# A change to a kernel

A Trainium2 kernel in raw Bass. Each change is traced through the code before it is run; then its result is given, and at the end why.

## The inputs

From the reference program:

~~~python
D_MODEL = 1024
BATCH = 1
SEQ = 256
DEPTH = 1
DEC_BATCH = 8
DEC_SEQ = 4
PAST_LEN = 2048
PAGE_SIZE = 128
D_MIX = D_MODEL
W_RWKV = D_MIX // 2
N_R = 64
H_R = W_RWKV // N_R
LORA_W = D_MODEL // 16
LORA_A = D_MODEL // 16
LORA_G = D_MODEL // 8
R_PROJ = 3 * W_RWKV + LORA_W + LORA_A + LORA_G
GN_EPS = 64e-5
W_GDN = D_MIX - W_RWKV
D_G = 128
H_G = W_GDN // D_G
GDN_CONV_DIM = 3 * W_GDN
CONV_W = 4
G_PROJ = GDN_CONV_DIM + W_GDN + 2 * H_G
P_TOT = R_PROJ + G_PROJ
GDN_CHUNK = 64
N_MEM = 256
H_X = 4
D_X = D_MODEL // H_X
N_EXPERTS = 32
TOP_K = 4
D_FF = D_MODEL
SWIGLU_LIMIT = 7.0
SWIGLU_ALPHA = 1.702
MOE_BLOCK = 128
RMS_EPS = 1e-6
kernel_name = 'hymba_rwkv7_gdn_memx_moe_step'
F32 = jnp.float32
~~~

The reference program's inputs, by name, type and shape:

~~~text
x_prompt: float32 [1, 256, 1024]
x_sample: float32 [8, 4, 1024]
mem_prompt: float32 [1, 256, 1024]
state_rwkv: float32 [1, 8, 8, 64, 64]
state_rwkv_shift: float32 [1, 8, 1792]
state_gdn: float32 [1, 8, 4, 128, 128]
state_gdn_conv: float32 [1, 8, 3, 1536]
cache_mem_k: float32 [1, 8, 256, 4, 256]
cache_mem_v: float32 [1, 8, 256, 4, 256]
norm_mix: float32 [1, 1024]
w_in: float32 [1, 1024, 3848]
mu_shift: float32 [1, 1792]
w0: float32 [1, 512]
w2_decay: float32 [1, 64, 512]
a0: float32 [1, 512]
a2_iclr: float32 [1, 64, 512]
g2_gate: float32 [1, 128, 512]
k_k: float32 [1, 512]
k_a: float32 [1, 512]
r_k: float32 [1, 8, 64]
lnx_w: float32 [1, 512]
lnx_b: float32 [1, 512]
conv_w: float32 [1, 4, 1536]
a_log: float32 [1, 4]
dt_bias: float32 [1, 4]
gdn_norm_w: float32 [1, 128]
w_out: float32 [1, 1024, 1024]
norm_cross: float32 [1, 1024]
norm_mem: float32 [1, 1024]
wq_x: float32 [1, 1024, 1024]
wk_x: float32 [1, 1024, 1024]
wv_x: float32 [1, 1024, 1024]
wo_x: float32 [1, 1024, 1024]
norm_ffn: float32 [1, 1024]
router_w: float32 [1, 1024, 32]
router_b: float32 [1, 32]
w1_e: float32 [1, 32, 1024, 2048]
b1_e: float32 [1, 32, 2048]
w2_e: float32 [1, 32, 1024, 1024]
b2_e: float32 [1, 32, 1024]
final_norm: float32 [1024]
~~~

## The kernel

This version passes the check below. Parts that the changes do not touch are left out, as marked.

~~~python
from contextlib import ExitStack
import concourse.bass as bass
from concourse import mybir
F32 = mybir.dt.float32
I32 = mybir.dt.int32
ALU = mybir.AluOpType
ACT = mybir.ActivationFunctionType
AXX = mybir.AxisListType.X
P = 128
D = 1024
KC = D // P
TP, NB, TS = 256, 8, 4
# ... lines 13 to 18 left out
R_PROJ = 3 * HR * NR + 256
# ... lines 20 to 30 left out
HX, DX = 4, 256
NE, TOPK = 32, 4
# ... lines 33 to 40 left out
        self.sem, self.n = sem, 0
# ... lines 42 to 61 left out
def build(nc, a, out):
    DEAD.clear()
    outer = ExitStack()
    with outer:
        def sb(st, name, shape, dt=F32, side="left"):
            return st.enter_context(nc.sbuf_tensor(name, shape, dt, side=side))
        ps = outer.enter_context(nc.psum_tensor("ps", [P, 8, 512], F32))
        ident = sb(outer, "ident", [P, P])
        ones = sb(outer, "ones", [P, P])
        x = sb(outer, "x", [P, 3, D])
# ... lines 72 to 81 left out
class Ahead:
    def __init__(self, nc, a, outer, sb):
        self.nc, self.a, self.outer, self.sb = nc, a, outer, sb
    def start(self):
        sem = semaphores(self.nc, self.outer, "ah")
# ... lines 87 to 89 left out
        self.wa = self.sb(self.outer, "wa", [P, KC, D], side="right")
# ... lines 91 to 99 left out
    def more(self):
        self.wb = self.sb(self.outer, "wb", [P, KC, D], side="right")
    def experts(self):
        self.wc, self.wd = (self.sb(self.outer, n, [P, HK, 2 * D], side="right") for n in ("wc1", "wd1"))
        self.w2 = self.sb(self.outer, "w2", [P, 2, HK, D], side="right")
        self.rw = self.big[:, 2304:2304 + KC * NE].rearrange("p (c e) -> p c e", c=KC)
        self.rb = self.big[:, 3542:3542 + NE]
# ... lines 107 to 109 left out
    def first_experts(self, sp):
# ... lines 111 to 115 left out
        for h in range(2):
            sp.dma_start(self.w2[:, h].unsqueeze(1), self.w2_d[h][:, 0:1]).then_inc(self.w2_in[h], 16)
        for h, w in enumerate((self.wc, self.wd)):
            sp.dma_start(w[:, :, :].unsqueeze(1), self.w1_d[h][:, 1:2]).then_inc(self.w1_in1[h], 16)
# ... lines 120 to 183 left out
def kv_views(kvb):
    return (kvb[:, 0:KC * NM].rearrange("p (n m) -> p n m", n=KC),
            kvb[:, KC * NM:KC * NM + 2 * D].rearrange("p (i n) -> p i n", i=2))
# ... lines 187 to 191 left out
        self.kind, self.i, self.group, self.at, self.n = kind, i, group, at, n
def pieces():
    cols, seq = [], []
    def group(c0, tiles):
        n = sum(min(P, w) for _, _, w in tiles)
        at = 0
# ... lines 198 to 200 left out
        cols.append((c0, n))
# ... lines 202 to 209 left out
def front(nc, a, out, sb, ps, ident, ones, x, g8, eps, m):
    with ExitStack() as st:
        sem = semaphores(nc, st, "in")
# ... lines 213 to 220 left out
        row = rc[0:1 + NB, 0:R_PROJ]
        prev, cvr, shr = rc[0:NS, 0:R_PROJ], rc[0:NB * NJ, 0:CONV], rc[NB * NJ:NS, 0:R_PROJ]
        h_tm = m.kvb[:, 0:3 * D].rearrange("p (i d) -> p i d", i=3)
        memx = rc[:, 0:2 * D].rearrange("p (i d) -> p i d", i=2)
# ... lines 225 to 244 left out
        def load_w(eng, g):
            c0, n = cols[g]
            eng.dma_start(wst[g % NG][:, :, 0:n], w_view[:, :, c0:c0 + n]).then_inc(w_in[g % NG], 16)
# ... lines 248 to 259 left out
        first = sb(st, "first", [P, 2, P])
# ... lines 261 to 285 left out
        with nc.Block() as block:
            @block.sync
            def _(sp):
# ... lines 289 to 321 left out
                sp.dma_start(out[3][0], row[0:1, :]).then_inc(stored, 16)
                sp.dma_start(out[9][0], row[1:1 + NB, :]).then_inc(stored, 16)
# ... lines 324 to 386 left out
            def _(pe):
# ... lines 388 to 528 left out
                def spread_norms(g):
# ... lines 530 to 532 left out
                    for i in range(HG):
                        r = slice(NS * i, NS * i + NS)
                        ins = nc.tensor.matmul(ps[:, 1 + i, 0:WV], first[r, g, :], nrm[r, g, 0:WV], start=True, stop=True,
# ... lines 536 to 586 left out
            def _(act):
# ... lines 588 to 622 left out
                for i, (_, n) in enumerate(TILES):
# ... lines 624 to 627 left out
                    nc.scalar.activation(stat[:n, i, 1:2], stat[:n, i, 0:1], ACT.Sqrt, bias=eps[:n, 0:1],
                                         scale=1.0 / D).then_inc(x_root, 1)
# ... lines 630 to 635 left out
                for t in range(len(seq)):
# ... lines 637 to 656 left out
                    elif t == 8:
# ... lines 658 to 661 left out
                        for i in range(2):
                            nc.scalar.activation(stat[:, i, 1:2], stat[:, i, 0:1], ACT.Sqrt, bias=eps[:, 0:1],
                                                 scale=1.0 / D).then_inc(mem_root, 1)
# ... lines 665 to 708 left out
                    elif t == 22:
# ... lines 710 to 712 left out
                        for i, b in enumerate((1, 2, 4, 5)):
                            n = min(512, R_PROJ - 512 * i)
                            ins = nc.scalar.copy(row[:, 512 * i:512 * i + n], ps[:1 + NB, b, 0:n])
# ... lines 716 to 741 left out
            def _(dve):
# ... lines 743 to 807 left out
                nc.vector.tensor_reduce(once[:, :], ident[:].rearrange("p (j t) -> p t j", j=4), AXX, ALU.add)
                d.step(dve, nc.vector.memset(sc[:, :, :], 0.0))
                nc.vector.tensor_copy(first[:, 0, :], over(once[:, 0], P))
                nc.vector.tensor_scalar(first[:, 1, :], over(once[:, 0], P), DG ** -0.5, None, ALU.mult)
# ... lines 812 to 863 left out
                nc.vector.tensor_reduce(m.bmask[:], bm4[:, :, :].rearrange("p m b -> p b m"), AXX, ALU.add)
# ... lines 865 to 940 left out
def over(ap, n, at=1):
    v = ap.unsqueeze(at)
    shape = list(v.shape)
    shape[at] = n
    return v.broadcast_to(shape)
class Inversion:
    def __init__(self, nc, ps, ident, m, sem, flats, own, mb, gmx, tinv, tinvg):
# ... lines 948 to 951 left out
        at = [mb[:, 0:U, 0, :], mb[:, U:2 * U, 0, :], gd]
        tr = [tinv[:, 0:U, :], tinv[:, U:2 * U, :], tg]
        gd_ok, cut, init, c_ok, tg_ok = sem("gd"), sem("cut"), sem("init"), sem("c_ok"), sem("tg_ok")
# ... lines 955 to 958 left out
        row = (2, 0, 1)
        steps = [(lv, g) for lv in range(1, LV) for g in row]
        order = [(kind, lv, g) for lv in range(1, LV) for kind in "XZ" for g in row]
# ... lines 962 to 968 left out
        def begin_cuts(pool, mb_ok, rows_done):
            for k, (lv, g) in enumerate(steps):
# ... lines 971 to 979 left out
                nc.gpsimd.tensor_tensor(ct[g], at[g], over(m.lv64[:, lv, :], U), ALU.mult).then_inc(c_ok, 1)
        def turn(g):
            nc.vector.transpose(tt[g], tr[g]).then_inc(t_ok[g], 1)
        def starts(dve):
            for g in range(NGR + 2):
                if g < NGR:
                    if g == 2:
                        dve.wait_ge(gd_ok, 2)
                    nc.vector.tensor_tensor(tr[g], at[g], over(m.lv64[:, 0, :], U), ALU.mult).then_inc(cut, 1)
                if 1 <= g <= NGR:
                    dve.wait_ge(cut, g)
                    nc.vector.tensor_tensor(tr[g - 1], over(m.id64[:, :], U), tr[g - 1], ALU.subtract).then_inc(init, 1)
# ... lines 992 to 1062 left out
        self.nc, self.ident, self.ps, self.hTm, self.kT, self.vtm = nc, ident, ps, hTm, kT, vtm
# ... lines 1064 to 1112 left out
def sample_step(nc, a, out, sb, ps, ident, ones, m):
    with ExitStack() as st:
        sem = semaphores(nc, st, "sa")
# ... lines 1116 to 1152 left out
        with nc.Block() as block:
# ... lines 1154 to 1172 left out
            def _(pool):
# ... lines 1174 to 1179 left out
                nc.gpsimd.tensor_tensor(sct[:, :, :], ati[:, :, :], over(m.lvl[:, 1, :], 3), ALU.mult).then_inc(ct_ok, 1)
# ... lines 1181 to 1303 left out
            def _(dve):
# ... lines 1305 to 1307 left out
                for q, dst in enumerate((mb, mk)):
                    dve.wait_ge(mm, q + 1)
                    nc.vector.tensor_tensor(dst[:, :, :, :].rearrange("p q j t -> p q (j t)"),
                                            ps[:, q, :].rearrange("p (q n) -> p q n", q=2),
                                            over(m.tr4[:, :, :].rearrange("p j t -> p (j t)"), 2), ALU.mult).then_inc(tm_ok, 1)
# ... lines 1313 to 1326 left out
                dch.step(dve, nc.vector.tensor_tensor(tinv[:, :, :], ati[:, :, :], over(m.lvl[:, 0, :], 3), ALU.mult))
                nc.vector.tensor_tensor(tinv[:, :, :], over(ident[:], 3), tinv[:, :, :], ALU.subtract).then_inc(in_ok, 1)
# ... lines 1329 to 1342 left out
                nc.vector.tensor_tensor(vm[:, :, :, :], over(vc, NB, 2), over(over(m.bmask[:, :], NR, 2), 2),
# ... lines 1344 to 1359 left out
                nc.vector.tensor_tensor(um[:, :, :, :], over(un[:, :, :], NB, 2), over(over(m.bmask[:, :], NR, 2), 2),
                                        ALU.mult).then_inc(um_ok, 1)
                dve.wait_ge(ug_ok, 1)
                nc.vector.tensor_tensor(ugm[:, :, :], over(ug[:, :], NB), over(m.bmask[:, :], DG, 2),
                                        ALU.mult).then_inc(ugm_ok, 1)
                for h in range(2):
                    nc.vector.tensor_tensor(sst[:, h], sst[:, h], over(m.glb[:, NB * h:NB * h + NB], DG, 2), ALU.mult)
# ... lines 1367 to 1377 left out
                nc.vector.tensor_tensor(mst[:, :, :, :], mst[:, :, :, :], over(m.plast[:, :, NCR:], NR, 3),
# ... lines 1379 to 1416 left out
def prompt_chunks(nc, out, sb, ps, ident, ones, m):
    with ExitStack() as st:
        sem = semaphores(nc, st, "pc")
# ... lines 1420 to 1439 left out
        order = ([("kt", 0), ("kt", 1), ("vt", 0), ("vt", 1)] + [("mb", c) for c in range(2)]
                 + [("row", 0), ("row", 1)] + [("gm", i, h) for i in range(2) for h in range(2)]
# ... lines 1442 to 1456 left out
        def products(pe):
            for i, q in enumerate(order):
# ... lines 1459 to 1465 left out
                if q[0] == "row":
# ... lines 1467 to 1500 left out
        def mask_products(dve):
            for q in by_dve:
                dve.wait_ge(pe_done, order.index(q) + 1)
                b = ps[:, bank[q], :]
                if q[0] == "row":
# ... lines 1506 to 1510 left out
                elif q[0] == "gm":
                    if q[1:] == (0, 0):
# ... lines 1513 to 1516 left out
                        dch.step(dve, nc.vector.tensor_tensor(dtm[:, :, 1, :], dt[:, :, :],
                                                              over(m.tri[:], NG), ALU.mult))
# ... lines 1519 to 1522 left out
                else:
                    u = PAIRS * q[1]
                    dst = mb if q[0] == "mb" else mk
                    nc.vector.tensor_tensor(dst[:, u:u + PAIRS], b.rearrange("p (u j t) -> p u j t", u=PAIRS, j=2),
                                            over(m.tr64h[:, :, :], PAIRS), ALU.mult).then_inc(v_done, 1)
# ... lines 1528 to 1622 left out
        with nc.Block() as block:
# ... lines 1624 to 1630 left out
            def _(pool):
                spread_rows(pool)
                inv.begin_cuts(pool, [(v_done, 1 + by_dve.index(("mb", 2 * g + 1))) for g in range(2)],
                               (pe_done, 1 + order.index(("row", 1))))
# ... lines 1635 to 1700 left out
            def _(dve):
# ... lines 1702 to 1705 left out
                for c in range(NCR):
# ... lines 1707 to 1724 left out
                    nc.vector.tensor_tensor(new, new, over(m.plast[:, :, c], NR, 2),
# ... lines 1726 to 1742 left out
def read_out(nc, out, sb, ps, ident, eps, m, ahead):
    with ExitStack() as st:
        sem = semaphores(nc, st, "ro")
# ... lines 1746 to 1754 left out
        with nc.Block() as block:
# ... lines 1756 to 1781 left out
            def _(dve):
                d.step(dve, nc.vector.tensor_reduce(mom[:, 0, :], y[:, :, :], AXX, ALU.add))
                d.step(dve, nc.vector.tensor_scalar(mom[:, 0, :], mom[:, 0, :], 1.0 / NR, None, ALU.mult))
                d.step(dve, nc.vector.tensor_tensor(y[:, :, :], y[:, :, :], over(mom[:, 0, :], NR, 2), ALU.subtract))
                d.step(dve, nc.vector.tensor_tensor(sqr, y[:, :, :], y[:, :, :], ALU.mult))
                nc.vector.tensor_reduce(mom[:, 1, :], sqr, AXX, ALU.add).then_inc(v_ok, 1)
                dve.wait_ge(v_ok, 1)
                d.step(dve, nc.vector.tensor_tensor(sqg, g[:, :, :], g[:, :, :], ALU.mult))
                nc.vector.tensor_reduce(mom[:, 3, 0:9], sqg, AXX, ALU.add).then_inc(v_ok, 1)
# ... lines 1791 to 1793 left out
                nc.vector.tensor_tensor(y[:, 0:16, :], y[:, 0:16, :], over(mom[:, 2, 0:16], NR, 2), ALU.mult).then_inc(
                    spread, 1)
                for q in range(4):
                    r, h = slice(NS * q, NS * q + NS), q % 2
                    ins = nc.vector.tensor_tensor(ye[r, :, 64 * h:64 * h + 64], y[r, 16:18, :],
                                                  over(mom[r, 2, 16:18], NR, 2), ALU.mult)
# ... lines 1800 to 1802 left out
                nc.vector.tensor_tensor(g[:, :, :], g[:, :, :], over(mom[:, 3, 0:9], DG, 2), ALU.mult).then_inc(gok, 1)
# ... lines 1804 to 1811 left out
                for p in range(PAIRS):
                    for h in range(2):
                        r = slice(64 * h, 64 * h + 64)
                        c0 = P * (p // 2) + 64 * (p % 2) + NS * h
                        ins = scaled(r, p, slice(TP, T), ps[r, 4, c0:c0 + NS])
# ... lines 1817 to 1849 left out
def attention(nc, a, out, ahead, sb, ps, ident, ones, x, g8, stat, eps, m):
    with ExitStack() as st:
        sem = semaphores(nc, st, "at")
        oT = ahead.oT = sb(ahead.outer, "oT", [P, KC, T])
        with ExitStack() as s0:
# ... lines 1855 to 1864 left out
            with ExitStack() as s1:
# ... lines 1866 to 1877 left out
                with nc.Block() as block:
# ... lines 1879 to 1948 left out
                    def _(act):
                        def square(k, i):
                            n = TILES[i][1]
                            nc.scalar.activation(junk[:n, D * (k % 2):D * (k % 2) + D], x[:n, i, :], ACT.Square,
# ... lines 1953 to 1971 left out
                        nc.scalar.activation(rstd[:, 2:3], ps[:, 7, 0:1], ACT.Sqrt, bias=eps[:, 0:1],
                                             scale=1.0 / D).then_inc(root_ok, 1)
                        act.wait_ge(sq_ok, 3)
                        nc.scalar.activation(rstd[:, 0:2], stat[:, 0:2, 0], ACT.Sqrt, bias=eps[:, 0:1],
                                             scale=1.0 / D).then_inc(root_ok, 1)
# ... lines 1977 to 1980 left out
                    def _(dve):
                        nc.vector.tensor_copy(rep4[:, :, :], over(ident[:NS, :NS], 4)).then_inc(rep_ok, 1)
# ... lines 1983 to 1986 left out
                        def keep(i, cs, done):
# ... lines 1988 to 1990 left out
                            nc.vector.tensor_tensor(hT[:, 0:cs, t0:t0 + n], src.rearrange("p (c t) -> p c t", c=cs),
                                                    over(g8[:, 1, 0:cs], n, 2), ALU.mult).then_inc(done, 1)
# ... lines 1993 to 2009 left out
def attend(nc, sb, ps, ident, qT, kT, v, oT, rstd, hT, qm, cache):
    with ExitStack() as st:
        sem = semaphores(nc, st, "ax")
# ... lines 2013 to 2027 left out
        with nc.Block() as block:
# ... lines 2029 to 2040 left out
            def _(pe):
# ... lines 2042 to 2091 left out
                for h in range(HX):
                    pe.wait_ge(t_ok, h + 1)
                    for dc in range(2):
                        for mt in range(2):
                            c0 = DX * h + P * dc
                            ins = nc.tensor.matmul(ps[:, out_bank[h], TP * dc:TP * dc + TP], v[:, mt, c0:c0 + P],
# ... lines 2098 to 2126 left out
            def _(dve):
                def largest(h):
                    dve.wait_ge(s_done, h + 1)
                    ch.step(dve, nc.vector.tensor_reduce(mx[:, 0, 2 * h:2 * h + 2],
                                                         ps[:, h, :].rearrange("p (i m) -> p i m", i=2), AXX, ALU.max,
# ... lines 2132 to 2134 left out
                def divide(h):
                    dve.wait_ge(e_ok, 2 * h + 2)
                    ch.step(dve, nc.vector.reciprocal(mx[:, 2, 2 * h:2 * h + 2], mx[:, 1, 2 * h:2 * h + 2]))
                    nc.vector.tensor_tensor(pr[:, 2 * h:2 * h + 2, :], pr[:, 2 * h:2 * h + 2, :],
                                            over(mx[:, 2, 2 * h:2 * h + 2], NM, 2), ALU.mult).then_inc(n_ok, 1)
# ... lines 2140 to 2161 left out
                ch.step(dve, nc.vector.tensor_reduce(smx[:, 0:1], ps[:, 7, 0:NM], AXX, ALU.max, negate=True))
# ... lines 2163 to 2202 left out
class Cache:
    def __init__(self, nc, a, sb, st, wb):
        sem = semaphores(nc, st, "ca")
        own = sb(st, "kvc", [P, 5, 2, D])
# ... lines 2207 to 2220 left out
CAP = 64
HK = 4
NQ = P
LIST = 2 * NE
def w1_view(a):
    return a["w1_e"][0].rearrange("e (h p c) n -> h p e c n", h=2, c=HK)
def load_w1(sp, a, ahead, h):
    w = (ahead.wa, ahead.wb)[h]
    sp.dma_start(w[:, :, :].rearrange("p (c g) n -> p c (g n)", g=2).unsqueeze(1),
                 w1_view(a)[h][:, 0:1]).then_inc(ahead.w1_in[h], 16)
def experts(nc, a, out, ahead, sb, ps, ident, ones, x, g8, stat, eps):
    with ExitStack() as st:
        sem = semaphores(nc, st, "mo")
        w2, w1_d, w2_d = ahead.w2, ahead.w1_d, ahead.w2_d
        w1 = [[w[:, :, :].rearrange("p (c g) n -> p c (g n)", g=2) for w in (ahead.wa, ahead.wb)],
              [w[:, :, :] for w in (ahead.wc, ahead.wd)]]
        w1_in, w2_in = [ahead.w1_in, ahead.w1_in1], ahead.w2_in
        gfx, big = ahead.gfx, ahead.big
        oT = ahead.oT
        early, later = (t[:, :, :].rearrange("p c t -> p (c t)") for t in (ahead.yT, oT))
        h_tm = early[:, 0:2 * D].rearrange("p (i d) -> p i d", i=2)
        part = early[:, 2 * D:2 * D + DX]
        code = big[:, 3976:3976 + 3 * NE].rearrange("p (i e) -> p i e", i=3)
# ... lines 2244 to 2256 stand in the diff
        offs = early[:, 2 * D + 96:2 * D + 108].rearrange("p (i e) -> p i e", i=3)
        y = later[:, 1024:1536]
# ... lines 2259 to 2265 stand in the diff
        th_ok, at_ok, y_ok = (sem(n) for n in ("th_ok", "at_ok", "y_ok"))
# ... lines 2267 to 2276 stand in the diff
        inverted, ended, grouped, last_in = (sem(n) for n in ("inverted", "ended", "grouped", "last_in"))
        whole = {0: x[:, 0, :], 1: x[:, 1, :], 2: xs}
        once4, group4 = x[:, 2, 0:NS], x[:, 2, P:2 * P].rearrange("p (j t) -> p j t", j=4)
        group_ok = sem("group_ok")
        ends = (0, 2, 1)
        last_bank = (6, 3, 0)
        UNITS = 48
        def as_w1(u):
            return slots[u % 5].rearrange("p (c n) -> p c n", c=HK)
        def as_w2(u):
            return slots[u % 5].rearrange("p (h c n) -> p h c n", h=2, c=HK)
        def unit(t, part):
# ... lines 2289 to 2292 left out
        def landed(more, u):
            first = sum(1 for v in range(5, u + 1) if v % 5 == u % 5)
            second = sum(1 for v in range(5, u + 1) if v % 5 == u % 5 and v in second_units)
            if u % 5 == 2:
                return 128 * more + 144 + 16 * first, 128 * more + 144 + 16 * second
            return 64 * more + 80 + 16 * first, 16 * second
# ... lines 2299 to 2308 left out
        def gather_tile(c, b, i, hs=range(2)):
            for h in hs:
                nc.tensor.matmul(ps[:, b + h, 0:4 * CAP], h_tm[:, i, P * (HK * h + c):P * (HK * h + c) + P],
                                 sel[:, i].rearrange("p e t -> p (e t)"), start=(i == 0), stop=False)
        def gather_samples(c, b):
            for j in range(4):
                r, m = slice(NS * j, NS * j + NS), CAP * (j % 2)
                ins = nc.tensor.matmul(ps[m:m + CAP, b + j // 2, 0:4 * CAP], hs[r, c, :],
# ... lines 2317 to 2323 left out
        def take_x(dst, c, b):
            nc.vector.tensor_tensor(dst, ps[:, b:b + 2, 0:4 * CAP].rearrange("p h (e t) -> p h e t", e=4),
                                    over(over(gfx[:, :, c], 4, 2), CAP, 3), ALU.mult).then_inc(xT_ok, 1)
        def select(tiles=range(3), done=None):
            for i in tiles:
                ins = nc.vector.tensor_tensor(sel[:, i], over(iota[:, :], 4), over(offs[:, i, :], CAP, 2),
                                              ALU.is_equal)
            ins.then_inc(sel_ok if done is None else done, 1)
        def weigh(e):
            for i in range(3):
                ins = nc.vector.tensor_scalar(gsel[:, i], over(iota[:, :], 2), off[:, i:i + 1],
                                              gate[:, i, e], ALU.is_equal, ALU.mult)
            ins.then_inc(g_ok, 1)
        def extra_rounds(eng):
            return eng.value_load(tab[0:1, LIST:LIST + 1], min_val=NE // 8 - 3, max_val=LIST // 8 - 4)
        with ExitStack() as rt:
# ... lines 2340 to 2344 left out
            sides = [slice(CAP * half, CAP * half + NE) for half in range(2)]
# ... lines 2346 to 2352 left out
            lg, mask = (room(2592 + 96 * j, 3, NE) for j in range(2))
            one, two = room(2784, 3, 4, NE), room(3168, 3, 2, NE)
            top, idf, sm = room(3360, 3, 8), room(3384, 3, 8), room(3408, 3, 2)
            mrep, hit = room(2048, 3, 4, NE), room(2432, 3, NE)
            lgT = big[:NE, 2560:2560 + NS]
# ... lines 2358 to 2368 left out
            shifted, ex, masked, counted, over_ok, ranked, hit_ok, listed = (
                sem(n) for n in ("shift", "exp", "mask", "count", "over", "rank", "hit", "list"))
            m_ok, gated, g_turned, spread, b2_in, tab_ok, bias_ok, xs_in = (
                sem(n) for n in ("m_ok", "gated", "g_turned", "spread", "b2_in", "tab_ok", "bias_ok", "xs_in"))
            pool_c, d = Count(sem("pool")), Count(sem("dve"))
            quarter = [slice(NS * j, NS * j + NS) for j in range(4)]
            first_bank = (6, 3, 6, 3)
            wo = ahead.wa
            halves = [(i, half) for i in range(2) for half in range(2)]
            def turned_at(i, c):
                t0, n = TILES[i]
                b, at = (7, NS * c) if i == 2 else (2 * i + c // 4, P * (c % 4))
                return ps[:, b, at:at + n]
            with nc.Block() as block:
                @block.sync
                def _(sp):
# ... lines 2385 to 2392 stand in the diff
                    def expert(k):
                        if isinstance(k, int):
                            return slice(k, k + 1)
                        return bass.ds(sp.value_load(tab[0:1, bass.ds(k, 1)], min_val=0, max_val=NE - 1), 1)
                    def next_w1(k, s):
                        e = expert(k + 2)
# ... lines 2399 to 2406 stand in the diff
                            sp.wait_ge((w2_half, w2_done)[h], k + 1)
                            sp.dma_start(w2[:, h].unsqueeze(1), w2_d[h][:, e]).then_inc(w2_in[h], 16)
                    for s in range(8):
                        next_w1(s, s)
                        next_w2(s)
                    sp.wait_ge(tab_ok, 1)
                    more = extra_rounds(sp)
                    with sp.Fori(0, more) as j:
                        for s in range(8):
                            next_w1(8 * j + 8 + s, s)
                            next_w2(8 * j + 8 + s)
                    def second_half(e, u, h):
                        sp.dma_start(as_w2(u)[:, h].unsqueeze(1), w2_d[h][:, e]).then_inc((slot_in, half_in)[h][u % 5], 16)
                    def first_half(e, u, h):
                        sp.dma_start(as_w1(u).unsqueeze(1), w1_d[h][:, e]).then_inc(slot_in[u % 5], 16)
                    for t in range(13):
                        k = 8 * more + 8 + t
                        e = expert(k + 1)
                        sp.wait_ge(w1_half, k + 1)
# ... lines 2426 to 2432 stand in the diff
                    k = 8 * more + 8 + 13
# ... lines 2434 to 2440 stand in the diff
                    sp.wait_ge(w2_done, k + 1)
                    for h in range(2):
                        second_half(e, unit(14, 2), h)
                    e = expert(k + 2)
                    sp.wait_ge(w1_half, k + 2)
                    u = unit(15, 2)
                    second_half(e, u, 0)
                    for j, done in enumerate((half_in[u % 5], last_in)):
                        cs = slice(2 * j, 2 * j + 2)
                        sp.dma_start(as_w2(u)[:, 1, cs].unsqueeze(1), w2_d[1][:, e, cs]).then_inc(done, 16)
                    sp.wait_ge(w1_done, k + 2)
                    fn = a["final_norm"]
                    sp.dma_start(gf, fn.partition_broadcast(P)).then_inc(gf_in, 16)
# ... lines 2454 to 2466 left out
                def _(pool):
# ... lines 2468 to 2473 left out
                    step(nc.gpsimd.iota(iota[:, :], [[1, CAP]], 0, 0, allow_small_or_imprecise_dtypes=True))
                    step(nc.gpsimd.iota(lists[:, 0, :], [[-NE, 4]], 0, 1, allow_small_or_imprecise_dtypes=True))
                    nc.gpsimd.memset(base[:, 0:NE], 1.0).then_inc(placed, 1)
# ... lines 2477 to 2481 left out
                def _(pe):
# ... lines 2483 to 2494 left out
                    def logits(i):
                        for c in range(KC):
# ... lines 2497 to 2502 left out
                            ins = nc.tensor.matmul(ps[:, 4, NE * i:NE * i + NE], hT[:, c, P * i:P * i + P], rw[:, c, :],
                                                   start=(c == 0), stop=(c == KC - 1))
                        ins.then_inc(logits_done, 1)
                    def sample_logits():
                        pe.wait_ge(kept_s, 1)
                        for c in range(KC):
                            ins = nc.tensor.matmul(ps[:NE, 6, 0:NS], rw[:, c, :], hT[:, c, TP:T], start=(c == 0),
                                                   stop=(c == KC - 1))
                        ins.then_inc(logits_done, 1)
                    def turn_logits():
                        pe.wait_ge(lgT_ok, 1)
                        for j, r in enumerate(quarter):
                            ins = nc.tensor.matmul(ps[r, 6, 2 * NE:3 * NE], lgT, ident[:NE, :NE], start=True, stop=True,
# ... lines 2516 to 2520 left out
                    def rank(i, j, first, last):
                        lhs = ones[:, :] if j < i else stri4.rearrange("p j t -> p (j t)") if i == 2 else stri
                        n = NS if i == j == 2 else P
                        return nc.tensor.matmul(ps[:, i, 0:NE], lhs, mask[:n, j, :], start=first, stop=last)
                    def route():
# ... lines 2526 to 2591 left out
                        for j in range(3):
                            for half in range(2):
                                ins = nc.tensor.matmul(ps[sides[half], 2, P * j:P * j + P], gate[:, j, :], ident[:], start=True,
                                                       stop=True, tile_position=(0, CAP * half))
# ... lines 2596 to 2603 left out
                    def combine(i, b):
                        if i == 2:
                            for j in (0, 2, 1, 3):
                                r = slice(CAP * (j // 2), CAP * (j // 2) + CAP)
                                ins = nc.tensor.matmul(ps[NS * j:NS * j + NS, b, 0:DX], gT[r, 2, NS * j:NS * j + NS],
                                                       y[r, DX * (j % 2):DX * (j % 2) + DX], start=True, stop=True,
                                                       tile_position=(CAP * (j // 2), NS * j))
                        else:
                            for half in range(2):
                                r = slice(CAP * half, CAP * half + CAP)
# ... lines 2614 to 2616 left out
                        k, p = 8 * j + 8 * o + s, 4 * o + s // 2
                        if t is None:
                            return (w1[s % 2], [(sem, 64 * j + 16 * p + 16) for sem in w1_in[s % 2]],
                                    w2, [(sem, 16 * k + 16) for sem in w2_in])
                        u = [unit(t, part) for part in range(3)]
                        return ([as_w1(u[0]), as_w1(u[1])], [(slot_in[v % 5], landed(j, v)[0]) for v in u[:2]],
                                as_w2(u[2]), [((slot_in, half_in)[h][u[2] % 5], landed(j, u[2])[h]) for h in range(2)])
                    def first_product(j, o, s, t):
                        k, first = 8 * j + 8 * o + s, o == 0 and s == 0
                        xe, p = expert_x(s), 4 * o + s // 2
                        wu, w1_ok, _, _ = weights(j, o, s, t)
                        if s % 4 == 0:
                            pe.wait_ge(xT_ok, k + 4)
# ... lines 2630 to 2641 stand in the diff
                                for g in range(2):
# ... lines 2643 to 2652 stand in the diff
                                                 start=True, stop=True).then_inc(listed, 1)
                        ins.then_inc(w1_done, 1)
                    def additions(j, o, s, more_x):
                        k, first = 8 * j + 8 * o + s, o == 0 and s == 0
                        pe.wait_ge(y_ok, k + 1)
                        if first:
                            pe.wait_ge(b2_in, 32)
                            pe.wait_ge(tab_ok, 1)
                        combine(0, 6)
                        if more_x:
                            pe.wait_ge(sel_ok, 2 * j + 2 * o + s // 4 + 2)
                            pe.wait_ge(xT_ok, k + 4)
                            gather(s % 4, 3)
# ... lines 2666 to 2678 left out
                    def second_part(wd, actT, b, h, cs):
                        for c in cs:
                            for half in range(2):
                                ins = nc.tensor.matmul(ps[CAP * half:CAP * half + CAP, b, :], actT[:, c, h, :],
# ... lines 2683 to 2743 left out
                def _(act):
                    def root(i, src, bias):
                        nc.scalar.activation(rstd[:, i:i + 1], src, ACT.Sqrt, bias=bias, scale=1.0 / D).then_inc(root_ok, 1)
# ... lines 2747 to 2784 left out
                    nc.scalar.copy(mrep, over(mask, 4, 2)).then_inc(m_ok, 1)
# ... lines 2786 to 2828 left out
                    def root(at):
# ... lines 2830 to 2833 left out
                        nc.scalar.activation(stat[:, i, 1:2], ps[:, 2, 0:1] if i == 2 else stat[:, i, 0:1], ACT.Sqrt,
                                             bias=eps[:, 0:1], scale=1.0 / D).then_inc(rooted, 1)
# ... lines 2836 to 2839 left out
                    root(1)
                    root(2)
                @block.vector
                def _(dve):
                    def add(i, b, done=None):
                        v, w = ((xs, ps[:, b, 0:DX]) if i == 2 else
                                (x[:, i, :].rearrange("p (h d) -> p h d", h=2), ps[:, b:b + 2, :]))
                        nc.vector.tensor_tensor(v, v, w, ALU.add).then_inc(add_ok if done is None else done, 1)
                    def listed_at(k):
                        if isinstance(k, int):
                            return slice(k, k + 1)
                        return bass.ds(dve.value_load(tab[0:1, bass.ds(k, 1)], min_val=0, max_val=NE - 1), 1)
                    def codes(e):
# ... lines 2853 to 2858 stand in the diff
                        nc.vector.tensor_scalar(hg[:, :], ps[:, 0, :], LIMIT, None, ALU.min).then_inc(hg_ok, 1)
                        nc.vector.tensor_scalar(hl[:, :], ps[:, 1, :], LIMIT, -LIMIT, ALU.min, ALU.max)
                        if more_x:
                            dve.wait_ge(cmb_done, 3 * k + 1)
                            add(0, 6)
                        dve.wait_ge(th_ok, k + 1)
                        nc.vector.scalar_tensor_tensor(hg[:, :], th[:, :], 1.0, hg[:, :], ALU.add, ALU.mult).then_inc(
                            glu_ok, 1)
                        dve.wait_ge(glu_ok, k + 1)
                        nc.vector.scalar_tensor_tensor(hl[:, :], hl[:, :], 1.0, hg[:, :], ALU.add, ALU.mult).then_inc(
                            act_ok, 1)
                        if not more_x:
                            dve.wait_ge(cmb_done, 3 * k + 1)
                            add(0, 6)
                        dve.wait_ge(cmb_done, 3 * k + 2)
                        add(1, 6 if more_x else 3)
                        dve.wait_ge(cmb_done, 3 * k + 3)
                        add(2, 0)
                        dve.wait_ge(gt_done, k + 1)
                        nc.vector.tensor_copy(gT[:, :, :].rearrange("p i t -> p (i t)"), ps[:, 1, 0:3 * P]).then_inc(
                            gt_ok, 1)
                        if more_x:
                            dve.wait_ge(gath_done, k + 5)
# ... lines 2882 to 2887 stand in the diff
                            weigh(e)
                        if more_x:
                            nc.vector.tensor_scalar(offs[:, :, s % 4], codes(listed_at(k + 8)), base_of(k + 8), None,
                                                    ALU.subtract).then_inc(offs_ok, 1)
                        if more_x and s % 4 == 3:
                            dve.wait_ge(offs_ok, k + 1)
                            select()
                    def add_half(k):
                        i, half = halves[k]
                        v = x[:, i, 512 * half:512 * half + 512]
                        nc.vector.tensor_tensor(v, v, ps[:, k, :], ALU.add).then_inc(added, 1)
                    def keep(i, b, cs, done):
# ... lines 2900 to 2902 left out
                        nc.vector.tensor_tensor(hT[:, cs, t0:t0 + n], ps[:, b, 0:n * k].rearrange("p (c t) -> p c t", c=k),
                                                over(g8[:, 3, cs], n, 2), ALU.mult).then_inc(done, 1)
                    def logit(i, src):
                        return nc.vector.scalar_tensor_tensor(lg[:, i, :], src, rstd[:, i:i + 1], rb, ALU.mult, ALU.add)
                    def choose(of, tiles):
# ... lines 2908 to 2914 left out
                        d.step(dve, nc.vector.tensor_tensor(one[:, of], over(over(iota[:, 0:NE], TOPK), len(tiles)),
                                                            over(idf[:, of, 0:TOPK], NE, 3), ALU.is_equal))
                        nc.vector.tensor_tensor(top[:, of, 4:8], top[:, of, 0:4], over(top[:, of, 0], 4, 2),
# ... lines 2918 to 2920 left out
                    def coded(of):
                        dve.wait_ge(masked, 1)
                        d.step(dve, nc.vector.scalar_tensor_tensor(code[:, of, :], ps[:, of, 0:NE], 1.0, mask[:, of], ALU.add,
                                                                   ALU.mult))
                        d.step(dve, nc.vector.tensor_scalar(offs[:, of, :], code[:, of, 0:4], 1.0, None, ALU.subtract))
                    nc.vector.tensor_copy(rep4, over(ident[:NS, :NS], 4)).then_inc(rep_ok, 1)
                    dve.wait_ge(summed, 1)
                    add_half(0)
                    dve.wait_ge(summed, 2)
                    add_half(1)
                    dve.wait_ge(summed, 4)
                    add_half(2)
                    dve.wait_ge(summed, 5)
                    v = x[:NS, 2, :].rearrange("p (h d) -> p h d", h=2)
                    nc.vector.tensor_tensor(v, v, ps[:NS, 5:7, :], ALU.add).then_inc(added, 1)
# ... lines 2936 to 2944 stand in the diff
                    dve.wait_ge(root_ok, 2)
                    nc.vector.reciprocal(rstd[:, 0::2], rstd[:, 0::2]).then_inc(inv_ok, 1)
                    dve.wait_ge(inv_ok, 1)
                    dve.wait_ge(ahead.rt_in, 48)
                    dve.wait_ge(logits_done, 1)
                    nc.vector.tensor_copy(lgT, ps[:NE, 6, 0:NS]).then_inc(lgT_ok, 1)
                    dve.wait_ge(placed, 1)
                    d.step(dve, nc.vector.tensor_scalar(lists[:, 1, :], lists[:, 0, :], 0.0, None, ALU.is_ge))
                    d.step(dve, nc.vector.tensor_reduce(q[:, Q_OFF:Q_OFF + 1], lists[:, 1, :], AXX, ALU.add))
                    d.step(dve, nc.vector.scalar_tensor_tensor(q[:, Q_E:Q_E + 1], q[:, Q_OFF:Q_OFF + 1], -float(NE),
                                                               lists[:, 0, 0:1], ALU.mult, ALU.add))
                    nc.vector.tensor_scalar(q[:, Q_OFF:Q_OFF + 1], q[:, Q_OFF:Q_OFF + 1], float(CAP), None, ALU.mult)
                    d.step(dve, nc.vector.tensor_scalar(q[:, Q_E:Q_E + 1], q[:, Q_E:Q_E + 1], float(NE), None, ALU.add))
                    dve.wait_ge(logits_done, 2)
                    logit(0, ps[:, 4, 0:NE])
                    dve.wait_ge(lg_turned, 1)
                    d.step(dve, logit(2, ps[:, 6, 2 * NE:3 * NE]))
# ... lines 2962 to 2974 left out
                    d.step(dve, logit(1, ps[:, 4, NE:2 * NE]))
                    choose(slice(1, 2), (1,))
                    dve.wait_ge(masked, 2)
                    dve.wait_ge(ranked, 2)
                    coded(slice(1, 3))
                    select((1, 2))
                    nc.vector.tensor_scalar(off[:, :], code[:, :, 0], 1.0, None, ALU.subtract).then_inc(off_ok, 1)
                    dve.wait_ge(ex, 1)
                    d.step(dve, nc.vector.tensor_reduce(sm[:, :, 0], top[:, :, 4:8], AXX, ALU.add))
                    d.step(dve, nc.vector.reciprocal(sm[:, :, 1], sm[:, :, 0]))
                    d.step(dve, nc.vector.tensor_tensor(top[:, :, 4:8], top[:, :, 4:8], over(sm[:, :, 1], 4, 2), ALU.mult))
                    d.step(dve, nc.vector.tensor_tensor(one, one, over(top[:, :, 4:8], NE, 3), ALU.mult))
                    d.step(dve, nc.vector.tensor_tensor(two, one[:, :, 0:2, :], one[:, :, 2:4, :], ALU.add))
                    nc.vector.tensor_tensor(gate[:, :, :], two[:, :, 0, :], two[:, :, 1, :], ALU.add).then_inc(gated, 1)
                    for c in range(2):
                        dve.wait_ge(gath_done, c + 1)
                        take_x(new_x(4 + c), c, first_bank[c])
                    dve.wait_ge(counted, 1)
                    nc.vector.tensor_tensor(q[:, Q_OVER:Q_OVER + 1], ps[:, 5, 0:1], q[:, Q_OFF:Q_OFF + 1],
                                            ALU.is_gt).then_inc(over_ok, 1)
                    d.step(dve, nc.vector.tensor_scalar(offs[:, :, :], code[:, :, 4:8], 1.0, None, ALU.subtract))
                    for c in range(2, 4):
                        dve.wait_ge(gath_done, c + 1)
                        take_x(new_x(4 + c), c, first_bank[c])
                    select()
                    dve.wait_ge(counted, 2)
                    d.step(dve, nc.vector.tensor_copy(q[:, Q_POS:Q_POS + 2], ps[:, 5, 0:2]))
                    d.step(dve, nc.vector.tensor_scalar(q[:, 6:7], q[:, Q_OVER:Q_OVER + 1], -1.0, -1000.0, ALU.add,
                                                        ALU.mult))
                    nc.vector.tensor_scalar(q[:, 7:8], q[:, Q_POS + 1:Q_POS + 2], 1.0 / 8, NE / 8 - 1 + 7.0 / 16,
                                            ALU.mult, ALU.add)
                    d.step(dve, nc.vector.tensor_tensor(q[:, Q_POS:Q_POS + 1], q[:, Q_POS:Q_POS + 1], q[:, 6:7], ALU.add))
                    nc.vector.tensor_scalar(q[:, 5:6], q[:, Q_OFF:Q_OFF + 1], 5.0 * CAP, None, ALU.subtract)
                    d.step(dve, nc.vector.tensor_scalar(hit[:, 0, :], iota[:, 0:NE], q[:, Q_POS:Q_POS + 1], None,
                                                        ALU.is_equal))
                    nc.vector.tensor_scalar(hit[:, 1, :], hit[:, 0, :], q[:, Q_E:Q_E + 1], None, ALU.mult)
                    nc.vector.tensor_scalar(hit[:, 2, :], hit[:, 0, :], q[:, 5:6], None, ALU.mult).then_inc(hit_ok, 1)
                    nc.vector.tensor_copy(tab[0:1, LIST + 1:LIST + 2], q[0:1, 7:8])
                    nc.vector.tensor_scalar(tab[0:1, LIST:LIST + 1], q[0:1, 7:8], 2.0, None, ALU.subtract)
                    nc.vector.tensor_copy(tab[0:1, 0:NE], iota[0:1, 0:NE])
                    dve.wait_ge(listed, 1)
# ... lines 3016 to 3021 stand in the diff
                        item(0, 0, s, True)
                    dve.wait_ge(tab_ok, 1)
                    more = extra_rounds(dve)
                    with dve.Fori(0, more) as j:
                        for s in range(8):
                            item(j, 1, s, True)
                    for s in range(8):
                        item(more, 1, s, True)
                    for s in range(8):
                        item(more, 2, s, s < 4)
                    nc.vector.tensor_reduce(once4, ident[:].rearrange("p (j t) -> p t j", j=4), AXX, ALU.add).then_inc(
                        group_ok, 1)
                    dve.wait_ge(group_ok, 1)
                    nc.vector.tensor_copy(group4, over(once4, 4)).then_inc(group_ok, 1)
# ... lines 3036 to 3045 left out
_INS = ['x_prompt', 'x_sample', 'mem_prompt', 'state_rwkv', 'state_rwkv_shift', 'state_gdn', 'state_gdn_conv',
# ... lines 3047 to 3049 left out
        'norm_ffn', 'router_w', 'router_b', 'w1_e', 'b1_e', 'w2_e', 'b2_e', 'final_norm']
_OUTS = [(1, TP, D), (NB, TS, D),
# ... lines 3052 to 3060 left out
    arrays, ins, outs = {}, {}, []
# ... lines 3062 to 3064 left out
        ins[name] = nc.dram_tensor(f"in_{name}_dram", arr.shape, _mybir.dt.from_np(arr.dtype),
                                   kind="ExternalInput").ap()
# ... lines 3067 to 3071 left out
~~~

## The check

Each version is built for the chip and then run in the instruction-level simulator with its race detector on. The run must end, and the outputs must be finite and agree with the reference within bounds. A version can fail by a data race, a semaphore race, a deadlock, NaN or inf, wrong values, a read of memory that it has not written, or a refusal by the build. The simulator fills memory that was never written with NaN and refuses most reads of bytes that still belong to an earlier tile. The race detector takes semaphore waits and drains, with what follows from them, as order. Queue order serves between TensorE's matmuls and transposes, except in the row-tile case below; on another engine it does not order a compute instruction's write after an earlier compute instruction's read, whatever the distance. It also counts as data races, when nothing orders them, two engines on one PSUM bank and 32-partition quadrant, reads included; two matmuls from different row tiles of one tiling mode into one bank and quadrant; and two Pool instructions in which different Q7 cores both read or both write the same 16 partitions, the cores being counted from each operand's start partition. A wait on an engine's compute instruction covers its earlier compute instructions. Most reads of SBUF or PSUM bytes last written under another tensor's name are refused, padding included.

## Change 1, to the kernel above

~~~diff
--- before.py
+++ after.py
@@ -2244,13 +2244,14 @@
         gate = early[:, 2 * D:2 * D + 3 * NE].rearrange("p (i e) -> p i e", i=3)
         tab = sb(st, "tab", [1, LIST + 2], I32)
         base, iota = big[:, 3848:3912], big[:, 3912:3976]
-        pick = early[:, 2 * D + P:2 * D + 2 * P].rearrange("p (r t) -> p r t", r=2)
         xeT = big[:, 0:2048].rearrange("p (a b h t) -> p a b h t", a=4, b=4, h=2)
         hg, hl, th = (big[:, 2048 + 512 * j:2560 + 512 * j] for j in range(3))
         xs = big[:, 3584:3840]
         sel = x[:, 2, 0:768].rearrange("p (i e t) -> p i e t", i=3, e=4)
         hs = x[:, 2, 768:1024].rearrange("p (c m) -> p c m", c=HK)
-        b1 = later[0:CAP + 2, 0:1024].rearrange("p (s n) -> p s n", s=2)
+        b1 = later[:, 0:512]
+        fold = later[:, 512:576]
+        bias_pick = later[:, 576:832].rearrange("p (s r t) -> p s r t", s=2, r=2)
         gsel = later[:, 1536:1920].rearrange("p (i r t) -> p i r t", i=3, r=2)
         gT = later[:, 1920:2304].rearrange("p (i t) -> p i t", i=3)
         off = early[:, 2 * D + 112:2 * D + 115]
@@ -2259,7 +2260,7 @@
         slots = [w.rearrange("p c n -> p (c n)") for w in (w1[0] + [w2[:, :, :, :].rearrange("p h c n -> p (h c) n")] + w1[1])]
         slot_in = [*ahead.w1_in, w2_in[0], *ahead.w1_in1]
         half_in = [sem(f"half_in{u}") for u in range(2)] + [w2_in[1]] + [sem(f"half_in{u}") for u in range(3, 5)]
-        b1_in = [sem(f"b1_in{s}") for s in range(2)]
+        b1_in, pick_ok, fold_ok = sem("b1_in"), sem("pick_ok"), sem("fold_ok")
         w1_half, w2_half = sem("w1_half"), sem("w2_half")
         w1_done, cmb_done, gath_done, gt_done, at_done, w2_done = (
             sem(n) for n in ("w1_done", "cmb_done", "gath_done", "gt_done", "at_done", "w2_done"))
@@ -2267,10 +2268,7 @@
         hg_ok, act_ok, add_ok, sel_ok, xT_ok, g_ok, gt_ok, glu_ok, off_ok, offs_ok = (
             sem(n) for n in ("hg_ok", "act_ok", "add_ok", "sel_ok", "xT_ok", "g_ok", "gt_ok", "glu_ok", "off_ok",
                              "offs_ok"))
-        b1_d = a["b1_e"][0].rearrange("e (g r n) -> g r e n", g=2, n=512)
-        def load_b1(sp, e, s):
-            for g in range(2):
-                sp.dma_start(b1[CAP * g:CAP * g + 2, s].unsqueeze(1), b1_d[g][:, e]).then_inc(b1_in[s], 16)
+        b1_d = a["b1_e"][0].rearrange("e (g r n) -> g e r n", g=2, n=512)
         gf, gf4, fy4 = w1[1][0][:, 0, 0:D], w1[1][0][:, 1, 0:DX], w1[1][0][:, 1, DX:2 * DX]
         fy = [h_tm[:, 0, :], h_tm[:, 1, :], fy4]
         gf_in, normed, stored, squared, rooted = (sem(n) for n in ("gf_in", "normed", "stored", "squared", "rooted"))
@@ -2385,8 +2383,10 @@
                     ahead.first_experts(sp)
                     sp.wait_ge(summed, 6)
                     load_w1(sp, a, ahead, 0)
-                    for s in range(2):
-                        load_b1(sp, slice(s, s + 1), s)
+                    for g in range(2):
+                        for half in range(2):
+                            at = 2 * NE * g + NE * half
+                            sp.dma_start(b1[at:at + NE], b1_d[g][:, half]).then_inc(b1_in, 16)
                     sp.wait_ge(y_ok, 1)
                     for half in range(2):
                         sp.dma_start(y[sides[half], :], a["b2_e"][0][:, 512 * half:512 * half + 512]).then_inc(b2_in, 16)
@@ -2399,8 +2399,6 @@
                         for h in range(2):
                             sp.wait_ge((w1_half, w1_done)[h], k + 1)
                             sp.dma_start(w1[s % 2][h].unsqueeze(1), w1_d[h][:, e]).then_inc(w1_in[s % 2][h], 16)
-                            if h == 0:
-                                load_b1(sp, e, s % 2)
                     def next_w2(k):
                         e = expert(k + 1)
                         for h in range(2):
@@ -2426,7 +2424,6 @@
                         for h in range(2):
                             second_half(e, unit(t + 1, 2), h)
                         e = expert(k + 2)
-                        load_b1(sp, e, t % 2)
                         for h in range(2):
                             sp.wait_ge((w1_done, w2_done)[h], k + 1)
                             first_half(e, unit(t + 2, h), h)
@@ -2434,7 +2431,6 @@
                     e = expert(k + 2)
                     sp.wait_ge(w1_half, k + 1)
                     first_half(e, unit(15, 0), 0)
-                    load_b1(sp, e, 1)
                     sp.wait_ge(w1_done, k + 1)
                     first_half(e, unit(15, 1), 1)
                     e = expert(k + 1)
@@ -2630,12 +2626,7 @@
                         if not first:
                             pe.wait_ge(add_ok, 3 * k)
                         pe.wait_ge(gt_ok, k + 1)
-                        pe.wait_ge(b1_in[s % 2], 128 * j + 32 * p + 32)
-                        for g in range(2):
-                            r = slice(CAP * g, CAP * g + 2)
-                            for half in range(2):
-                                ins = nc.tensor.matmul(ps[CAP * half:CAP * half + CAP, g, :], pick[r, half, :],
-                                                       b1[r, s % 2, :], start=True, stop=False)
+                        pe.wait_ge(pick_ok, k + 1)
                         for h in range(2):
                             pe.wait_ge(*w1_ok[h])
                             for c in range(HK):
@@ -2643,10 +2634,17 @@
                                     for half in range(2):
                                         c0 = D * g + 512 * half
                                         ins = nc.tensor.matmul(ps[CAP * half:CAP * half + CAP, g, :], xe[:, h, c, :],
-                                                               wu[h][:, c, c0:c0 + 512], start=False,
+                                                               wu[h][:, c, c0:c0 + 512], start=(h == 0 and c == 0),
                                                                stop=(h == 1 and c == HK - 1))
                             if h == 0:
                                 ins.then_inc(w1_half, 1)
+                                if first:
+                                    pe.wait_ge(b1_in, 64)
+                                for g in range(2):
+                                    r = slice(2 * NE * g, 2 * NE * g + 2 * NE)
+                                    for half in range(2):
+                                        nc.tensor.matmul(ps[CAP * half:CAP * half + CAP, g, :], bias_pick[r, s % 2, half, :],
+                                                         b1[r, :], start=False, stop=False)
                             if h == 0 and first:
                                 pe.wait_ge(hit_ok, 1)
                                 nc.tensor.matmul(ps[:, 6, 0:2 * NE], ones[:], hit[:, 1:3, :].rearrange("p j m -> p (j m)"),
@@ -2853,6 +2851,9 @@
                         return code[:, :, e].rearrange("p i o -> p (i o)")
                     def base_of(k):
                         return base[:, k:k + 1] if isinstance(k, int) else base[:, bass.ds(k, 1)]
+                    def choose_bias(e, s):
+                        row = fold.rearrange("p (r e) -> p r e", r=2)[:, :, e]
+                        nc.vector.tensor_copy(bias_pick[:, s], row.broadcast_to([P, 2, CAP])).then_inc(pick_ok, 1)
                     def item(j, o, s, more_x):
                         k = 8 * j + 8 * o + s
                         dve.wait_ge(w1_done, k + 1)
@@ -2882,6 +2883,7 @@
                             take_x(new_x(s), s % 4, 3)
                         if more_x or s < 7:
                             e = listed_at(k + 1)
+                            choose_bias(e, (s + 1) % 2)
                             nc.vector.tensor_scalar(off[:, :], codes(e), base_of(k + 1), None,
                                                     ALU.subtract).then_inc(off_ok, 1)
                             dve.wait_ge(off_ok, k + 2)
@@ -2936,9 +2938,6 @@
                     keep(0, 0, slice(0, 4), kept0)
                     keep(0, 1, slice(4, 8), kept0)
                     keep(2, 7, slice(0, KC), kept_s)
-                    for half in range(2):
-                        r = slice(CAP * half, CAP * half + CAP)
-                        nc.vector.tensor_copy(pick[r, :, :], over(ident[r, CAP * half:CAP * half + 2], CAP, 2))
                     dve.wait_ge(sq_ok, 3)
                     nc.vector.tensor_scalar(stat[:, 1, 1:2], stat[:, 1, 0:1], 1.0 / D, RMS_EPS, ALU.mult,
                                             ALU.add).then_inc(bias_ok, 1)
@@ -3016,6 +3015,9 @@
                     nc.vector.tensor_copy(tab[0:1, NE:LIST], ps[0:1, 6, 0:NE])
                     nc.vector.tensor_scalar(base[:, NE:LIST], ps[:, 6, NE:2 * NE], 5.0 * CAP + 1.0, None,
                                             ALU.add).then_inc(tab_ok, 1)
+                    nc.vector.tensor_reduce(fold, ident[:].rearrange("p (j t) -> p t j", j=2), AXX, ALU.add).then_inc(fold_ok, 1)
+                    dve.wait_ge(fold_ok, 1)
+                    choose_bias(slice(0, 1), 0)
                     dve.wait_ge(off_ok, 1)
                     weigh(slice(0, 1))
                     for s in range(8):
~~~

### Trace

1. Hunks in order.
- Views: `pick` is removed. `b1` becomes `later[:, 0:512]`, `fold` is `later[:, 512:576]`, `bias_pick` is `later[:, 576:832]`.
- Semaphores: the `b1_in` pair becomes one `b1_in`, with `pick_ok` and `fold_ok` added.
- `b1_d` is re-viewed as g, e, r, n, and `load_b1` is gone.
- SP: four DMAs load all biases; the per-expert loads go from `next_w1`, the 13-step loop and the tail.
- PE `first_product`: the bias matmuls move from before the weight matmuls to after the `h == 0` half; a wait on `pick_ok` is added; `start` moves to `h == 0 and c == 0`.
- DVE: `choose_bias` is added, called in `item` and once before the first `weigh`. The `pick` copies go, and the `fold` reduction is added after `tab_ok`.

2. Do the new views overlap? `later` is `oT` flattened, read as `[P, KC, T]` with T at 256 + 32 = 288, so 2304 columns. `b1` takes 0 to 512, `fold` 512 to 576, and `bias_pick` 2·2·64 = 256 columns, 576 to 832. Next comes `y = later[:, 1024:1536]`, then `gsel` and `gT` up to 2304. They are disjoint, all inside one tensor name, and no SBUF is added.

3. Bias load. With g=0, half=0, `at` is 0; then 32, 64, 96. `b1_d[g][:, half]` is 32 experts by 512 columns, into 32 partitions by 512: shapes agree. Four DMAs at 16 each give 64, and `pe.wait_ge(b1_in, 64)` is the full count, so no partial completion can satisfy it. The DMAs follow `sp.wait_ge(summed, 6)`, the wait that also frees `wa` from the output projection which reads `oT`. The lines that increment `summed` are left out. PE waits for the biases only at `first`; `b1` is never rewritten, so later items need nothing more.

4. The selector's values. `fold` sums `ident` viewed as "p (j t) -> p t j" with j=2, so fold[p, t] is 1 where p mod 64 equals t. `row` takes columns 32r + e: for r=0 the ones sit at partitions e and 64+e, for r=1 at 32+e and 96+e. That is exactly where rows (g, half, e) of `b1` lie. The `e` slice has length one, so `row` is [P, 2, 1], broadcast to [P, 2, 64], matching `bias_pick[:, s]`. The values are right, and both are SBUF operands on the Vector engine starting at partition 0.

5. PSUM flags. Each bank g and 64-partition half is now opened by the matmul at h=0, c=0 with `start=True`. Halves 0 and 1 occupy different quadrants, and the Trainium skill's PSUM page limits the clearing to bank and written quadrants. So half 1's start leaves half 0's bits alone. The bias then adds with `start=False`, and h=1, c=3 has `stop=True`. The sum is complete.

6. Row tiles. The bias matmuls contract over 64 partitions: g=0 uses rows 0–63 into bank 0, g=1 rows 64–127 into bank 1. Within this mode each bank sees one row tile. Could the preceding `combine(2, ...)` into bank 0, which uses row tiles 0 and 64, overlap the bias? `pe.wait_ge(add_ok, 3 * k)` precedes the product for non-first items, and the adds follow `cmb_done`. That is ordered.

7. The `ins` variable. Bias matmuls are not assigned to it, so `ins.then_inc(w1_done, 1)` still lands on the last weight matmul, after the biases in queue order. `w1_half` is incremented by the last h=0 matmul, before them; its consumers reload weights, not `b1`.

8. Slot reuse in `bias_pick`. In item k the Vector engine writes slot (k+1)%2, last read by product k−1. It has passed `dve.wait_ge(w1_done, k + 1)`, which covers product k and all earlier PE work. For s=0 of the first round it writes slot 1, `pick_ok` reaching 2, wanted by product 1 as k+1 = 2. In the middle, k=8 follows s=7, writing slot 0; product 8 has s%2 = 0. At the last item `more_x or s < 7` is false, and no product needs one. The counts match for every k, provided the first increment happens.

9. Does the first increment happen? Product 0 on PE has `pe.wait_ge(pick_ok, k + 1)`, that is `pick_ok >= 1`, standing before `for h in range(2)`. The only increments are inside `choose_bias`. Its first call, `choose_bias(slice(0, 1), 0)`, stands after the `base[...]` write that increments `tab_ok`, and so after `dve.wait_ge(listed, 1)`. The other calls are inside `item`, later still on the Vector queue.

10. Who increments `listed`? The printed line is the `hit` matmul in `first_product`, `nc.tensor.matmul(ps[:, 6, 0:2 * NE], ones[:], hit[:, 1:3, :]...` with `.then_inc(listed, 1)`, under `if h == 0 and first:`. This is inside the h loop, after the h=0 weight matmuls, hence after the `pick_ok` wait in PE program order. Its result in `ps[0:1, 6, 0:NE]` is just what the Vector engine reads after the wait, so this matmul must be the intended source.

11. Run by hand. PE reaches product 0 and needs `pick_ok` at 1; it is 0. The Vector engine issues the `hit` writes, `hit_ok` becomes 1, it fills part of `tab`, then stops at `listed >= 1`; `listed` is 0. PE cannot pass to the `hit` matmul until `pick_ok`; the Vector engine cannot reach `choose_bias` until `listed`. Neither queue can step over a wait. Before the change, product 0 waited at this place on `b1_in`, raised by SP, so no cycle existed.

12. Could another path break the cycle? No other printed line increments `pick_ok`, which this diff introduces, and the diff shows all its uses. A hidden extra increment of `listed` would let the Vector engine read bank 6 before the table is written, so nothing printed suggests one. SP stops too, at `tab_ok` or earlier, and supplies neither semaphore.

13. Weighing. Shapes, values, banks, flags and slots close. The cycle of steps 9 to 11 holds on every schedule, independent of timing, and no earlier fault with certainty was found. The forecast is that PE and the Vector engine wait on each other for ever at the first expert's first product.

Verdict before the run: it deadlocks (chance of passing: 3 in 100).

### Result

The version deadlocked.

~~~text
DeadlockException: Deadlock detected!
simulate(): machine quiescent with 29 timeline(s) still parked — deadlock:
  core 0 I-12531: parked on SemWait { wait: SyncWait { sync_type: semaphore, id: 96, ant_name: Some("barrier_Pool_Activation_PE_DVE_SP_gather"), wait_mode: sem_ge_imm, wait_value: Some(4), wait_reg: None }, receive_overhead_ns: 8 }
  core 0 I-4848: parked on SemWait { wait: SyncWait { sync_type: semaphore, id: 208, ant_name: Some("mo_w1_half"), wait_mode: sem_ge_imm, wait_value: Some(1), wait_reg: None }, receive_overhead_ns: 0 }
  core 0 I-6320: parked on SemWait { wait: SyncWait { sync_type: semaphore, id: 210, ant_name: Some("mo_pick_ok"), wait_mode: sem_ge_imm, wait_value: Some(1), wait_reg: None }, receive_overhead_ns: 12 }
  core 0 I-9465: parked on SemWait { wait: SyncWait { sync_type: semaphore, id: 197, ant_name: Some("mo_hg_ok"), wait_mode: sem_ge_imm, wait_value: Some(1), wait_reg: None }, receive_overhead_ns: 8 }
[cut]
~~~

## Trying a fix

Steps 9 to 11 found this cycle: I-6320 is product 0's `mo_pick_ok >= 1`. I-4848 at `mo_w1_half >= 1` and I-9465 at `mo_hg_ok >= 1` starve behind it; the `listed` wait is in the cut part. The first selector must precede it.

~~~diff
--- before.py
+++ after.py
@@ -3012,11 +3012,11 @@
                     nc.vector.tensor_scalar(tab[0:1, LIST:LIST + 1], q[0:1, 7:8], 2.0, None, ALU.subtract)
                     nc.vector.tensor_copy(tab[0:1, 0:NE], iota[0:1, 0:NE])
+                    nc.vector.tensor_reduce(fold, ident[:].rearrange("p (j t) -> p t j", j=2), AXX, ALU.add).then_inc(fold_ok, 1)
+                    dve.wait_ge(fold_ok, 1)
+                    choose_bias(slice(0, 1), 0)
                     dve.wait_ge(listed, 1)
                     nc.vector.tensor_copy(tab[0:1, NE:LIST], ps[0:1, 6, 0:NE])
                     nc.vector.tensor_scalar(base[:, NE:LIST], ps[:, 6, NE:2 * NE], 5.0 * CAP + 1.0, None,
                                             ALU.add).then_inc(tab_ok, 1)
-                    nc.vector.tensor_reduce(fold, ident[:].rearrange("p (j t) -> p t j", j=2), AXX, ALU.add).then_inc(fold_ok, 1)
-                    dve.wait_ge(fold_ok, 1)
-                    choose_bias(slice(0, 1), 0)
                     dve.wait_ge(off_ok, 1)
                     weigh(slice(0, 1))
~~~

`pick_ok` reaches 1 without `listed`, so PE can reach the `hit` matmul and release the Vector engine. Expert 0 needs no table. Counts and space stay unchanged. The earlier write into `later` follows `logits_done` and `gath_done` waits, which likely cover the output projection's reads of `oT`. The remaining risk is an unprinted use of those columns or a fault in the bias products that the deadlock hid. Chance of passing: 85 in 100.

The patched version passed the check.

The run confirms that the cycle is gone and that no second fault stood behind it in the check; the patched version was not run on a chip. The patch cures the fault and keeps the whole change. `tab_ok` now follows the first selector.

"The first selector must precede it" is too strong: PE's `pick_ok` wait and bias matmuls could instead follow the `hit` matmul. "the `listed` wait is in the cut part" is inferred from the code. That the waits cover the reads of `oT` rests on left-out lines, as its "likely" admits.

## Why change 1 failed

A wait that is not met holds back the work queued after it on its engine. Before the change the wait in front of product 0's bias was for `b1_in`, raised by DMAs that needed nothing from `listed`. A chip would hang too: the Trainium skill's page on debugging hangs names an unsatisfiable set of semaphore waits as a cause.

The trace in hindsight. Steps 9 to 11 decided it, and they hold. Recounted: four DMAs of 16 give the 64 of step 3; `oT` holds 8 × 288 = 2304 columns, with `bias_pick` ending at 832 before `y` at 1024; `pick_ok` reaches 2 for product 1.

Step 3 leaned on the left-out lines that raise `summed`, and step 12 on there being no hidden increment of `listed`; the deadlock fits the latter. Step 12's "at `tab_ok` or earlier" fits the `mo_w1_half` wait, likely SP's. The patched version keeps the views, flags and slots of steps 2 to 8, and the check accepted them.

To carry over. When a wait is added on one engine for a value another engine produces, list every wait ahead of the first producing instruction and check that none needs, directly or through another engine's wait, work queued behind the new wait, with first-trip extras such as `if h == 0 and first:` included.
